# A change to a kernel

A Trainium2 kernel in raw Bass. Each change is traced through the code before it is run; then its result is given, and at the end why.

## The inputs

From the reference program:

~~~python
D_MODEL = 1024
BATCH = 1
SEQ = 256
DEPTH = 1
HEAD_DIM = 64
D_MIX = D_MODEL
MOBA_HEADS = 8
MOBA_BLOCK = 256
MOBA_TOPK = 3
DIFF_HEADS = 4
DIFF_V_DIM = 2 * HEAD_DIM
Q_BLOCK = 128
MOBA_W = MOBA_HEADS * HEAD_DIM
DIFF_QK_W = DIFF_HEADS * 2 * HEAD_DIM
DIFF_V_W = DIFF_HEADS * DIFF_V_DIM
PROJ_COLS = 3 * MOBA_W + 2 * DIFF_QK_W + DIFF_V_W
SPLITS = (MOBA_W, 2 * MOBA_W, 3 * MOBA_W, 3 * MOBA_W + DIFF_QK_W, 3 * MOBA_W + 2 * DIFF_QK_W)
PEER_HEADS = 8
PEER_N_KEYS = 128
PEER_N_EXPERTS = PEER_N_KEYS * PEER_N_KEYS
PEER_D_QUERY = 256
PEER_D_HALF = PEER_D_QUERY // 2
PEER_TOPK = 16
PEER_CHUNK = 128
RMS_EPS = 1e-6
kernel_name = 'hybrid_moba_diffattn_peer_layer'
_drawn_inputs = setup_inputs
def setup_inputs(seed: int = 0) -> dict:
    key = jax.random.key(seed)
    ks = jax.random.split(key, 13)
    f32 = jnp.float32
    def nrm(k, shape, scale):
        return jax.random.normal(k, shape, f32) * scale
    def gain(k, shape):
        return 1.0 + 0.02 * jax.random.normal(k, shape, f32)
    return {
        'x': nrm(ks[0], (BATCH, SEQ, D_MODEL), 1.0),
        'norm1_g': gain(ks[1], (DEPTH, D_MODEL)),
        'w_in': nrm(ks[2], (DEPTH, D_MODEL, PROJ_COLS), D_MODEL ** -0.5),
        'moba_qk_norm_g': gain(ks[3], (DEPTH, 2, HEAD_DIM)),
        'diff_qk_norm_g': gain(ks[4], (DEPTH, 2, HEAD_DIM)),
        'diff_lambda': nrm(ks[5], (DEPTH, 4, HEAD_DIM), 0.1),
        'diff_subln_g': gain(ks[6], (DEPTH, DIFF_V_DIM)),
        'w_out': nrm(ks[7], (DEPTH, D_MIX, D_MODEL), D_MIX ** -0.5),
        'norm2_g': gain(ks[8], (DEPTH, D_MODEL)),
        'peer_w_query': nrm(ks[9], (DEPTH, D_MODEL, PEER_HEADS * PEER_D_QUERY), D_MODEL ** -0.5),
        'peer_sub_keys': nrm(ks[10], (DEPTH, PEER_HEADS, 2, PEER_N_KEYS, PEER_D_HALF), PEER_D_HALF ** -0.5),
        'peer_u': nrm(ks[11], (DEPTH, PEER_N_EXPERTS, D_MODEL), D_MODEL ** -0.5),
        'peer_v': nrm(ks[12], (DEPTH, PEER_N_EXPERTS, D_MODEL), 0.3),
    }
def setup_inputs(seed=0):
    import zlib
    import numpy as np
    out = dict(_drawn_inputs(seed))
    spreads = {}
    factors = {'moba_qk_norm_g': 5.768, 'diff_qk_norm_g': 3.136, 'diff_subln_g': 3.366, 'norm2_g': 3.195}
    for name, (base, spread) in spreads.items():
        noise = np.random.default_rng([zlib.crc32(name.encode()), seed]).standard_normal(out[name].shape)
        drawn = base * np.exp(spread * noise) if base else spread * noise
        out[name] = __import__('jax').numpy.asarray(drawn.astype(out[name].dtype))
    for name, factor in factors.items():
        out[name] = (out[name] * factor).astype(out[name].dtype)
    return out
~~~

## The kernel

This version passes the check below. Parts that the changes do not touch are left out, as marked.

~~~python
import math
from contextlib import ExitStack
import concourse.bass as bass
from concourse import mybir
F32 = mybir.dt.float32
F32R = mybir.dt.float32r
U32 = mybir.dt.uint32
BF16 = mybir.dt.bfloat16
ALU = mybir.AluOpType
ACT = mybir.ActivationFunctionType
AX = mybir.AxisListType
P = 128
SEQ = 256
D = 1024
HALVES = SEQ // P
KD = D // P
HEAD = 64
MOBA_HEADS = 8
DIFF_HEADS = 4
COLS = 512
TOPK = 16
PEER_HEADS = 8
N_KEYS = 128
HP = PEER_HEADS * 2
EPS = 1e-6
LAM_INIT = 0.8 - 0.6 * math.exp(-0.3 * 0)
MASKED = -1.0e30
REMOVED = -3.0e38
W_LOADS = 4
W_PARTS = 3
CHUNK = 4 * COLS
PROJ_CHUNKS = 12
SBUF_END = 229344
CAND_ROWS = 17
BLOCK_ORDER = [3, 4, 0, 1, 5, 2]
QK_TURN = {0: 0, 1: 1, 2: 2, 3: 3}
QK_TENSOR = [2, 3, 0, 1]
INSTANCES = MOBA_HEADS + 2 * DIFF_HEADS
U_RING = 10
V_RING = 9
DIAG_RING = 8
GROUP = 4
LAG = 8
ADDED_ROWS = (245, 247, 249, 251, 253, 254)
UNITS = HALVES * PEER_HEADS
GATHERS = UNITS * TOPK
GROUPS = GATHERS // GROUP
UNIT_GROUPS = TOPK // GROUP
SBUF_X_GROUPS = 3
PROBS = 9
PROBS_BANK = [2, 2, 3, 5, 5, 0, 1, 0, 1]
MIXES_READY = {0: 1, 3: 2, 4: 3}
MIX_AFTER = {0: 0, 4: 1, 6: 4}
D_VALUES = [1, 5]
M_VALUES = [3, 9]
M_EXPS = [4, 12]
SK_BANK = [5, 7, 7, 5]
G1, G2, GQK, GSUB = 0, 8, 16, 20
N_GAINS = 21
def layer(nc, x, norm1_g, w_in, moba_g, diff_g, diff_lambda, subln_g, w_out, norm2_g, w_query, sub_keys,
          peer_u, peer_v, out):
    keep = ExitStack()
    base = (nc.sbuf_base + 31) // 32 * 32
    class Region:
        def __init__(self, at, end=None):
            self.at = at
            self.end = end
        def put(self, name, shape, dt=F32):
            t = nc.alloc_sbuf_tensor_at(name, shape, dt, offset=self.at)
            size = 2 if dt == BF16 else 4
            for n in shape[1:]:
                size *= n
            self.at += (size + 31) // 32 * 32
            assert self.end is None or self.at <= self.end
            return t
    whole = Region(base)
    ident = whole.put("ident", [P, P])
    gains = whole.put("gains", [P, N_GAINS])
    g2_row = whole.put("g2_row", [P, D])
# ... lines 80 to 82 left out
    tiny = {}
# ... lines 84 to 87 left out
        tiny[name] = whole.put("t_" + name, [P, n])
# ... lines 89 to 107 left out
    def block_of(size):
        at = whole.at
        whole.at += size
        assert whole.at <= SBUF_END
        return at
    K = 1024
# ... lines 114 to 138 left out
    squares = Region(sq_at).put("squares", [P, 2, COLS])
    skT = Region(skt_at).put("skT", [P, HP, N_KEYS])
    scaled = Region(scaled_at).put("scaled", [P, HALVES, D])
# ... lines 142 to 153 left out
    featT = [Region(normed_at).put("featT0", [P, KD, P]), Region(xn_at + 4 * K).put("featT1", [P, KD, P])]
# ... lines 155 to 166 left out
    with keep:
        xg = keep.enter_context(nc.psum_tensor("xg", [P, 2, COLS], F32))
        ps = [xg[:, 0, :], xg[:, 1, :]]
        ps += [keep.enter_context(nc.psum_tensor(f"bank{i}", [P, COLS], F32)) for i in range(2, 8)]
        def sem(name):
            return keep.enter_context(nc.semaphore(name))
        x_loaded = [sem(f"x_loaded{h}") for h in range(HALVES)]
        gains_loaded = sem("gains_loaded")
# ... lines 175 to 178 left out
        g2_loaded = sem("g2_loaded")
# ... lines 180 to 189 left out
        ssq_done = sem("ssq_done")
# ... lines 191 to 226 left out
        x2_done = sem("x2_done")
        rstd2_ready = sem("rstd2_ready")
        x2_scaled = sem("x2_scaled")
        featT_done = sem("featT_done")
        featT_ready = [sem("featT_ready_low"), sem("featT_ready_high")]
        xg_ready = sem("xg_ready")
# ... lines 233 to 236 left out
        scores_ready = sem("scores_ready")
# ... lines 238 to 246 left out
        y_ready = [sem(f"y_ready{h}") for h in range(HALVES)]
        def y_bank(h, c):
            return 6 + h - 2 * c
        def query_event(e):
            return divmod(e, HP)
        def multiplied(n):
            return n - sum(r < n for r in ADDED_ROWS)
        def need(eng, s, value):
            if not isinstance(value, int) or value > 0:
                eng.wait_ge(s, value)
        def w_source(j):
            if j >= PROJ_CHUNKS:
                kh, c = divmod(j - PROJ_CHUNKS, 2)
                m, kh = w_out, 1 - kh
            else:
                w, kh = divmod(j, 2)
                m, c = w_in, BLOCK_ORDER[w]
            return m[0, kh * COLS:(kh + 1) * COLS, c * COLS:(c + 1) * COLS].rearrange("(k p) n -> p k n", p=P)
        def instance(n):
            if n < MOBA_HEADS:
                return 0, n // 2, HEAD * (n % 2)
            i, j = divmod(n - MOBA_HEADS, 2)
            return 1, i, HEAD * j
        def batch(b):
            h, at = (0, b) if b < 4 else (1, b - 4)
            wide = 4 // (h + 1)
            pair, r = divmod(at, 2)
            diff = pair < DIFF_HEADS // wide
            first = MOBA_HEADS + 2 * wide * pair + r if diff else 2 * (wide * pair - DIFF_HEADS) + r
            return h, wide, diff, first
        def batch_bank(b):
            return b % 2 + (2 if b < 4 else 0)
        def columns(b):
            h, wide, _, first = batch(b)
            c = h * INSTANCES + first
            return slice(c, c + 2 * wide - 1, 2)
        def soft_cols(b):
            h, wide, _, _ = batch(b)
            return [slice(t * (h + 1) * P, (t + 1) * (h + 1) * P) for t in range(wide)]
        def normalise(eng, q):
            eng.tensor_tensor(normed[:, q % 2, :].rearrange("p (h d) -> p h d", d=HEAD),
                              qk_raw[:, q % 2, :].rearrange("p (h d) -> p h d", d=HEAD),
                              tiny["qk_rs"][:, 8 * q:8 * q + 8].unsqueeze(2).to_broadcast([P, 8, HEAD]), ALU.mult)\
               .then_inc(normed_ready, 1)
        def group_bank(w, h):
            return h + 2 if w == 0 else h
        block = keep.enter_context(nc.Block())
        @block.sync
        def _(sp):
            for h in range(HALVES):
                sp.dma_start(x_sb[:, h, :], x[0, h * P:(h + 1) * P, :]).then_inc(x_loaded[h], 16)
            for j in range(PROJ_CHUNKS + 4):
                if j >= W_LOADS:
                    sp.wait_ge(w_lo_done, j - W_LOADS + 1)
                sp.dma_start(w_raw[:, j % W_LOADS, :].rearrange("p (k n) -> p k n", k=4), w_source(j))\
                  .then_inc(w_loaded[j % W_LOADS], 16)
                if j == 0:
                    rows = [(G1, KD, norm1_g[0].rearrange("(r c) -> r c", c=P)), (G2, KD, norm2_g[0].rearrange("(r c) -> r c", c=P)),
                            (GSUB, 1, subln_g)]
                    for r, n, src in rows:
                        sp.dma_start(gain_rows[r:r + n, :], src).then_inc(gains_loaded, 16)
                    for r, src in ((GQK, moba_g[0]), (GQK + 2, diff_g[0])):
                        for c in range(2):
                            sp.dma_start(gain_rows[r:r + 2, c * HEAD:(c + 1) * HEAD], src).then_inc(gains_loaded, 16)
                    sp.dma_start(lam_in[:, :], diff_lambda.rearrange("a b c -> a (b c)").to_broadcast([P, 4 * HEAD]))\
                      .then_inc(lam_loaded, 16)
                if j == 3:
                    sp.dma_start(g2_row[:, :], norm2_g.to_broadcast([P, D])).then_inc(g2_loaded, 16)
                if j == 5:
                    sp.dma_start(sk_nat[:, :, :], sub_keys[0].rearrange("h a n d -> n (h a) d")).then_inc(sk_loaded, 16)
            def query_weights(i):
                sp.dma_start(wq[i][:, :, :], w_query[0, :, i * 256:(i + 1) * 256].rearrange("(k p) n -> p k n", p=P))\
                  .then_inc(wq_loaded[i], 16)
# ... lines 320 to 324 left out
            query_weights(3)
            sp.wait_ge(x2_done, 4)
            for i in range(4, PEER_HEADS):
                query_weights(i)
            sp.wait_ge(y_ready[0], 2)
            sp.dma_start(out[0, 0:P, :], y_rows[0][:, :]).then_inc(stored, 16)
            for c in range(2):
                sp.wait_ge(y_ready[1], c + 1)
                sp.dma_start(out[0, P:SEQ, c * COLS:(c + 1) * COLS], y_rows[1][:, c * COLS:(c + 1) * COLS]).then_inc(stored, 16)
            sp.wait_ge(stored, 16 * 3)
        @block.gpsimd
        def _(pool):
# ... lines 337 to 344 left out
            for h in range(MOBA_HEADS - 1, -1, -1):
                if h == 0:
                    pool.wait_ge(pool_step, 2 + MOBA_HEADS - 1)
                pool.tensor_scalar(bias_t[:, h, :], dist[:, :], 2.0 ** -(h + 1), None, ALU.mult).then_inc(pool_step, 1)
            pool.wait_ge(pool_step, 2 + MOBA_HEADS)
            pool.affine_select(out=bias_t[:, :, :], in_=bias_t[:, :, :], compare_op=ALU.is_ge, fill=MASKED,
# ... lines 351 to 358 left out
            def gather_u(n):
                u, s = divmod(n, TOPK)
                need(pool, u_used, n - U_RING + 1)
                pool.indirect_dma_start(u_rows[n % U_RING][:, :], None, peer_u[0],
                                        bass.IndirectOffsetOnAxis(ap=expert[:, u, s:s + 1], axis=0))\
                    .then_inc(u_landed[n % U_RING], 16)
            def gather_v(n):
                u, s = divmod(n, TOPK)
                if n - V_RING in ADDED_ROWS:
                    pool.wait_ge(v_added, ADDED_ROWS.index(n - V_RING) + 1)
                else:
                    need(pool, v_used, multiplied(n - V_RING + 1))
                pool.indirect_dma_start(v_rows[n % V_RING][:, :], None, peer_v[0],
                                        bass.IndirectOffsetOnAxis(ap=expert[:, u, s:s + 1], axis=0))\
                    .then_inc(v_landed[n % V_RING], 16)
# ... lines 374 to 391 left out
        def _(act):
            act.wait_ge(ident_ready, 1)
            act.activation(tiny["unused"][:, :], ident[:, 0:2], ACT.Sqrt)
            for h in range(HALVES):
                act.wait_ge(x_loaded[h], 16)
                act.activation(scaled[:, h, :], x_sb[:, h, :], ACT.Square, accum_out=tiny["ssq"][:, h:h + 1])\
                   .then_inc(ssq_done, 1)
            def w_upper(j):
                act.wait_ge(w_loaded[j % W_LOADS], 16 * (j // W_LOADS + 1))
                need(act, w_used, j - W_PARTS + 1)
                act.activation(w_hi[:, j % W_PARTS, :, :].rearrange("p k n -> p (k n)"), w_raw[:, j % W_LOADS, :], ACT.Copy)\
                   .then_inc(w_hi_done, 1)
# ... lines 404 to 406 left out
            act.wait_ge(gainsT_done, 1)
            act.activation(gains[:, :], ps[0][:, 0:N_GAINS], ACT.Copy).then_inc(gains_ready, 1)
            act.wait_ge(gains_ready, 1)
            act.activation(gains[:, GQK:GQK + 3:2], gains[:, GQK:GQK + 3:2], ACT.Copy, scale=HEAD ** -0.5)\
# ... lines 411 to 422 left out
            def group_copy(w, h):
                if h == 0:
                    act.wait_ge(proj_done, w + 1)
                else:
                    act.wait_ge(w_used, 2 * w + 2)
                if w in QK_TURN:
                    need(act, normed_ready, 2 * QK_TURN[w] + h - 1)
                    to = qk_raw[:, h, :]
                else:
                    to = v_sb[:, 5 - w, h, :]
                act.activation(to, ps[group_bank(w, h)][:, :], ACT.Copy).then_inc(copied, 1)
            def qkT_evac(q):
                b, h = QK_TENSOR[q // 2], q % 2
                act.wait_ge(qkT_done, q + 1)
                to = qt[h][:, b // 2, :, :] if b % 2 == 0 else kt[:, b // 2, :, h * P:(h + 1) * P]
                act.activation(to, ps[4 + h][:, :].rearrange("p (b t) -> p b t", b=4), ACT.Copy,
                               scale=gains[:, GQK + b:GQK + b + 1]).then_inc(qkT_ready, 1)
            def skT_evac(j):
                act.wait_ge(skT_done, j + 1)
                act.activation(skT[:, 4 * j:4 * j + 4, :], ps[SK_BANK[j]][:, :].rearrange("p (a n) -> p a n", a=4), ACT.Copy)\
                   .then_inc(skT_ready, 1)
            def exponentials(b):
                h, wide, diff, first = batch(b)
                act.wait_ge(nmax_ready, b + 1)
                for t, cols in enumerate(soft_cols(b)):
                    c = h * INSTANCES + first + 2 * t
                    ins = act.activation(soft[:, b % 4, cols], soft[:, b % 4, cols], ACT.Exp,
                                         bias=tiny["nmax"][:, c:c + 1], accum_out=tiny["sums"][:, c:c + 1])
                ins.then_inc(exp_done, 1)
            def probs_evac(s):
                act.wait_ge(probsT_done, s + 1)
                need(act, values_done, s - 1)
                act.activation(probsT[:, s % 2, :], ps[PROBS_BANK[s]][:, :], ACT.Copy).then_inc(probsT_ready, 1)
            def d_squares(h):
                act.wait_ge(values_done, D_VALUES[h])
                act.activation(scaled[:, h, 0:COLS], ps[7][:, :], ACT.Square).then_inc(d_sq_done, 1)
            def d_deviation(h):
                act.wait_ge(d_ms_ready, h + 1)
                act.activation(tiny["d_sd"][:, 4 * h:4 * h + 4], tiny["d_ms"][:, 4 * h:4 * h + 4], ACT.Sqrt).then_inc(d_sd_ready, 1)
            def mixT_evac(h, kh):
                act.wait_ge(mixT_done, 2 * h + 2 - kh)
                act.activation(mixT[h][:, 4 * kh:4 * kh + 4, :].rearrange("p k t -> p (k t)"), ps[5 + 2 * kh][:, :], ACT.Copy,
                               scale=gains[:, GSUB:GSUB + 1] if kh else 1.0).then_inc(mixT_ready, 1)
            for j in range(PROJ_CHUNKS):
                w = j // 2
# ... lines 468 to 478 left out
                if turn is not None:
                    need(act, qk_ms_ready, turn)
                    act.wait_ge(copied, 2 * w)
                    act.activation(squares[:, :, :].rearrange("p a b -> p (a b)"), qk_raw[:, :, :].rearrange("p a b -> p (a b)"),
                                   ACT.Square).then_inc(sq_done, 1)
                    cols = slice(16 * turn, 16 * turn + 16)
                    act.wait_ge(qk_ms_ready, turn + 1)
                    act.activation(tiny["qk_sd"][:, cols], tiny["qk_ms"][:, cols], ACT.Sqrt).then_inc(qk_sd_ready, 1)
                if j == 5:
                    qkT_evac(2)
# ... lines 489 to 503 left out
            d_deviation(0)
            group_copy(5, 0)
            probs_evac(1)
            probs_evac(2)
            mixT_evac(0, 1)
            mixT_evac(0, 0)
            def x2_squares(h):
                for c in range(2):
                    act.wait_ge(x2_done, 2 * h + c + 1)
                    act.activation(scaled[:, h, c * COLS:(c + 1) * COLS], ps[y_bank(h, c)][:, :], ACT.Square,
                                   accum_out=tiny["ssq2"][:, 2 * h + c:2 * h + c + 1]).then_inc(ssq_done, 1)
            def x2_deviation(h):
                act.wait_ge(ms_ready, h + 2)
                act.activation(tiny["sd2"][:, h:h + 1], tiny["ms2"][:, h:h + 1], ACT.Sqrt).then_inc(sd_ready, 1)
            def x2_scale(h, cs):
                act.wait_ge(rstd2_ready, h + 1)
                for c in cs:
                    act.activation(scaled[:, h, c * COLS:(c + 1) * COLS], ps[y_bank(h, c)][:, :], ACT.Copy,
                                   scale=tiny["rstd2"][:, h:h + 1]).then_inc(x2_scaled, 1)
            def feat_evac(h, quad):
                act.wait_ge(featT_done, 2 * h + quad + 1)
                for k in range(4 * quad, 4 * quad + 4):
                    ins = act.activation(featT[h][:, k, :], ps[2 + quad][:, (k % 4) * P:(k % 4 + 1) * P],
                                         ACT.Copy, scale=gains[:, G2 + k:G2 + k + 1])
                ins.then_inc(featT_ready[0], 1)
            def scores_evac(e):
                h, hp = query_event(e)
                act.wait_ge(scores_done, e + 1)
                i, a = divmod(hp, 2)
                if h == 0:
                    need(act, expert_ready, i - 3)
                to = (scores0[:, i % 4, a, :], scores1[:, i, a, :])[h]
                act.activation(to, ps[2 + e % 2][:, 0:P], ACT.Copy).then_inc(scores_ready, 1)
            def query_evac(e):
                act.wait_ge(query_done, e + 1)
                if e >= 2:
                    act.wait_ge(scores_done, e - 1)
                act.activation(qT[:, e % 2, :], ps[2 + e % 2][:, 0:P], ACT.Copy).then_inc(query_ready, 1)
            x2_squares(0)
            x2_deviation(0)
            x2_scale(0, (1,))
            skT_evac(0)
            feat_evac(0, 0)
            skT_evac(1)
            query_evac(0)
            query_evac(1)
            scores_evac(0)
            scores_evac(1)
            exponentials(4)
            exponentials(5)
            act.wait_ge(late_v_done, 1)
            act.activation(v_sb[:, 0, 1, :], ps[5][:, :], ACT.Copy).then_inc(copied, 1)
            query_evac(2)
            query_evac(3)
            scores_evac(2)
# ... lines 559 to 569 left out
            def gate_exp(u):
                act.wait_ge(gexp_in, u + 1)
                act.activation(gexp[:, u, :], gexp[:, u, :], ACT.Exp).then_inc(gexp_done, 1)
            def gelu(g):
                u, s = divmod(g * GROUP, TOPK)
                act.wait_ge(u_used, (g + 1) * GROUP)
                act.activation(h_gelu[:, u % 4, s:s + GROUP], h_dot[:, u % 4, s:s + GROUP], ACT.Gelu).then_inc(gelu_done, 1)
            def diagonal(n):
                u, s = divmod(n, TOPK)
                m = multiplied(n)
                need(act, v_used, m - DIAG_RING + 1)
                act.activation(diag[:, m % DIAG_RING, :], ident[:, :], ACT.Copy, scale=act_w[:, u % 4, s:s + 1])\
                   .then_inc(diag_ready, 1)
# ... lines 583 to 587 left out
            act.wait_ge(probsT_ready, PROBS)
            act.wait_ge(xg_ready, 1)
            for c in range(2):
                act.activation(xg[:, c, :], scaled[:, 0, c * COLS:(c + 1) * COLS], ACT.Copy).then_inc(xg_in_psum, 1)
            d_squares(1)
            d_deviation(1)
            for g in range(GROUPS + 1):
                if g < GROUPS:
                    gelu(g)
                if g == 11:
                    x2_deviation(1)
                if g == 13:
                    x2_scale(1, (0, 1))
                if g:
                    act.wait_ge(act_ready, g)
                    for n in range((g - 1) * GROUP, g * GROUP):
                        if n not in ADDED_ROWS:
                            diagonal(n)
                        if n == 9:
                            mixT_evac(1, 1)
                            mixT_evac(1, 0)
                        if n == 25:
                            x2_squares(1)
                        if n == 56:
                            feat_evac(1, 0)
                            feat_evac(1, 1)
                        u, at = divmod(n - 2, TOPK)
                        if u == 0:
                            if at == 4:
# ... lines 617 to 647 left out
        def _(dve):
            steps = [0]
            def mark(ins):
                steps[0] += 1
                ins.then_inc(dve_step, 1)
                return steps[0]
            def link(ins):
                dve.wait_ge(dve_step, mark(ins))
            dve.wait_ge(ssq_done, 2)
            dve.tensor_scalar(tiny["ms"][:, :], tiny["ssq"][:, :], 1.0 / D, EPS, ALU.mult, ALU.add).then_inc(ms_ready, 1)
            dve.wait_ge(sd_ready, 1)
            link(dve.reciprocal(tiny["rstd"][:, :], tiny["sd"][:, :]))
# ... lines 660 to 662 left out
            def w_rest(j):
                dve.wait_ge(w_hi_done, j + 1)
                dve.tensor_tensor(w_lo[:, j % W_PARTS, :, :].rearrange("p k n -> p (k n)"), w_raw[:, j % W_LOADS, :],
                                  w_hi[:, j % W_PARTS, :, :].rearrange("p k n -> p (k n)").bitcast(F32), ALU.subtract)\
                   .then_inc(w_lo_done, 1)
# ... lines 668 to 682 left out
            def bias_and_max(b):
                h, wide, diff, first = batch(b)
                dve.wait_ge(logits_done, b + 1)
                logits, to = ps[batch_bank(b)][:, :], soft[:, b % 4, :]
                logits, shaped = (a.rearrange("p (i k) -> p i k", i=wide) for a in (logits, to))
                head = first - MOBA_HEADS - b % 2 + 1 if diff else first
                table = bias_t[:, head:head + 2 * wide - 1:2, P - h * P:SEQ]
                link(dve.tensor_tensor(shaped, logits, table, ALU.add))
                dve.tensor_reduce(tiny["nmax"][:, columns(b)], shaped, AX.X, ALU.max, negate=True).then_inc(nmax_ready, 1)
# ... lines 692 to 710 left out
            def d_mean(h):
                dve.wait_ge(d_sq_done, h + 1)
                link(dve.tensor_reduce(tiny["d_ss"][:, 4 * h:4 * h + 4], scaled[:, h, 0:COLS].rearrange("p (h d) -> p h d", d=P),
                                       AX.X, ALU.add))
                dve.tensor_scalar(tiny["d_ms"][:, 4 * h:4 * h + 4], tiny["d_ss"][:, 4 * h:4 * h + 4], 1.0 / P, EPS,
                                  ALU.mult, ALU.add).then_inc(d_ms_ready, 1)
            def d_scale(h):
                dve.wait_ge(d_sd_ready, h + 1)
                link(dve.reciprocal(tiny["d_rs"][:, 4 * h:4 * h + 4], tiny["d_sd"][:, 4 * h:4 * h + 4]))
                dve.tensor_tensor(scaled[:, h, COLS:D].rearrange("p (h d) -> p h d", d=P),
                                  ps[7][:, :].rearrange("p (h d) -> p h d", d=P),
                                  tiny["d_rs"][:, 4 * h:4 * h + 4].unsqueeze(2).to_broadcast([P, DIFF_HEADS, P]),
                                  ALU.mult).then_inc(mix_ready, 1)
            def moba_scale(h):
                c = h * INSTANCES
                dve.wait_ge(exp_done, M_EXPS[h])
                link(dve.reciprocal(tiny["rsum"][:, c:c + MOBA_HEADS], tiny["sums"][:, c:c + MOBA_HEADS]))
                dve.wait_ge(values_done, M_VALUES[h])
                dve.tensor_tensor(scaled[:, h, 0:COLS].rearrange("p (h d) -> p h d", d=HEAD),
                                  ps[5][:, :].rearrange("p (h d) -> p h d", d=HEAD),
                                  tiny["rsum"][:, c:c + MOBA_HEADS].unsqueeze(2).to_broadcast([P, MOBA_HEADS, HEAD]),
                                  ALU.mult).then_inc(mix_ready, 1)
            for j in range(PROJ_CHUNKS):
                w = j // 2
# ... lines 735 to 769 left out
            def x2_mean(h):
                dve.wait_ge(ssq_done, 2 + 2 * h + 2)
                link(dve.tensor_tensor(tiny["ssq2s"][:, h:h + 1], tiny["ssq2"][:, 2 * h:2 * h + 1],
                                       tiny["ssq2"][:, 2 * h + 1:2 * h + 2], ALU.add))
                dve.tensor_scalar(tiny["ms2"][:, h:h + 1], tiny["ssq2s"][:, h:h + 1], 1.0 / D, EPS, ALU.mult, ALU.add)\
                   .then_inc(ms_ready, 1)
            def x2_rstd(h):
                dve.wait_ge(sd_ready, h + 2)
                dve.reciprocal(tiny["rstd2"][:, h:h + 1], tiny["sd2"][:, h:h + 1]).then_inc(rstd2_ready, 1)
            x2_mean(0)
            x2_rstd(0)
            dve.wait_ge(rstd2_ready, 1)
            dve.tensor_scalar(scaled[:, 0, 0:COLS], ps[y_bank(0, 0)][:, :], tiny["rstd2"][:, 0:1], None, ALU.mult)\
               .then_inc(x2_scaled, 1)
            dve.wait_ge(featT_done, 2)
            for k in range(4, KD):
                ins = dve.tensor_scalar(featT[0][:, k, :], ps[3][:, (k % 4) * P:(k % 4 + 1) * P], gains[:, G2 + k:G2 + k + 1],
                                        None, ALU.mult)
            ins.then_inc(featT_ready[1], 1)
            bias_and_max(4)
            bias_and_max(5)
            dve.wait_ge(g2_loaded, 16)
            dve.tensor_tensor(scaled[:, 0, :], scaled[:, 0, :], g2_row[:, :], ALU.mult).then_inc(xg_ready, 1)
            def top_keys(u):
                h, i = divmod(u, PEER_HEADS)
                r2 = u % 2
                dve.wait_ge(scores_ready, HP * h + 2 * i + 2)
                score = [(scores0[:, i % 4, a, :], scores1[:, i, a, :])[h] for a in range(2)]
                at, last = [0, 0], 0
                for r in range(2):
                    top = slice(8 * r, 8 * r + 8)
                    for a in range(2):
                        if r:
                            dve.wait_ge(dve_step, at[a])
                        at[a] = mark(dve.max(key_val[:, r2, a, top], score[a]))
                    for a in range(2):
                        dve.wait_ge(dve_step, at[a])
                        last = mark(dve.max_index(key_idx[:, r2, a, top], key_val[:, r2, a, top], score[a]))
                        if r == 0:
                            at[a] = mark(dve.match_replace(score[a], key_val[:, r2, a, top], score[a], REMOVED))
                return last
# ... lines 811 to 825 left out
            def experts(u):
# ... lines 827 to 841 left out
                dve.scalar_tensor_tensor(expert[:, u, :], pair_idx[:, 0, :], float(N_KEYS), pair_idx[:, 1, :],
                                         ALU.mult, ALU.add).then_inc(expert_ready, 1)
            keys_at, positions_at = [0] * UNITS, [0] * UNITS
            def route(u, part):
                if part == 0:
                    keys_at[u] = top_keys(u)
                elif part == 1:
                    positions_at[u] = top_candidates(u, keys_at[u])
                else:
                    dve.wait_ge(dve_step, positions_at[u])
                    experts(u)
                    dve.tensor_tensor(gexp[:, u, :], best[:, u % 2, :], best[:, u % 2, 0:1].to_broadcast([P, TOPK]),
                                      ALU.subtract).then_inc(gexp_in, 1)
            def dots(g):
                x_of = scaled[:, 0, :] if g < SBUF_X_GROUPS else xg[:, :, :].rearrange("p c n -> p (c n)")
                for n in range(g * GROUP, (g + 1) * GROUP):
                    u, s = divmod(n, TOPK)
                    row = u_rows[n % U_RING]
                    dve.wait_ge(u_landed[n % U_RING], 16 * (n // U_RING + 1))
                    dve.tensor_tensor_reduce(out=row[:, :], in0=row[:, :], in1=x_of, scale=1.0, scalar=0.0,
                                             op0=ALU.mult, op1=ALU.add, accum_out=h_dot[:, u % 4, s:s + 1])\
                       .then_inc(u_used, 1)
            def weights(g):
                u, s = divmod(g * GROUP, TOPK)
                if g % UNIT_GROUPS == 0:
                    dve.wait_ge(gexp_done, u + 1)
                    link(dve.tensor_reduce(gsum[:, 0, u:u + 1], gexp[:, u, :], AX.X, ALU.add))
                    link(dve.reciprocal(gsum[:, 1, u:u + 1], gsum[:, 0, u:u + 1]))
                    link(dve.tensor_scalar(gate[:, u % 2, :], gexp[:, u, :], gsum[:, 1, u:u + 1], None, ALU.mult))
                dve.wait_ge(gelu_done, g + 1)
                dve.tensor_tensor(act_w[:, u % 4, s:s + GROUP], h_gelu[:, u % 4, s:s + GROUP],
                                  gate[:, u % 2, s:s + GROUP], ALU.mult).then_inc(act_ready, 1)
            dve.wait_ge(iota_ready, 1)
            for part in range(3):
# ... lines 876 to 881 left out
            bias_and_max(9)
            dve.wait_ge(xg_ready, 1)
            for g in range(GROUPS):
                if g == SBUF_X_GROUPS:
                    dve.wait_ge(xg_in_psum, 2)
                if g == GROUPS // 2:
                    dve.wait_ge(x2_scaled, 4)
                    dve.tensor_tensor(xg[:, :, :].rearrange("p c n -> p (c n)"), scaled[:, 1, :], g2_row[:, :], ALU.mult)\
                       .then_inc(xg_ready, 1)
                    dve.wait_ge(xg_ready, 2)
                dots(g)
                if g == 0:
                    route(1, 0)
                    bias_and_max(10)
                    bias_and_max(11)
# ... lines 897 to 902 left out
                    route(1, 2)
                    d_scale(1)
                if g == 2:
                    moba_scale(1)
                if g == 10:
                    x2_mean(1)
                if g == 12:
                    x2_rstd(1)
                u, at = divmod(g - 2, UNIT_GROUPS)
                if 0 < u and at < 3 and u + 2 < UNITS:
                    route(u + 2, at)
                if g == 4:
                    route(2, 0)
# ... lines 916 to 919 left out
            for k, n in enumerate(ADDED_ROWS):
# ... lines 921 to 924 left out
                if k == 0:
                    dve.tensor_scalar(added[:, :], row, weight, None, ALU.mult).then_inc(v_added, 1)
                else:
                    dve.wait_ge(v_added, k)
                    dve.scalar_tensor_tensor(added[:, :], row, weight, added[:, :], ALU.mult, ALU.add).then_inc(v_added, 1)
            dve.wait_ge(v_added, len(ADDED_ROWS))
            dve.wait_ge(v_used, multiplied(GATHERS))
            for c in range(2):
                cols = slice(c * COLS, (c + 1) * COLS)
                dve.tensor_tensor(y_rows[1][:, cols], ps[y_bank(1, c)][:, :], added[:, cols], ALU.add).then_inc(y_ready[1], 1)
        @block.tensor
        def _(pe):
# ... lines 937 to 939 left out
            for pair in range(4):
                for i in range(2):
                    k = 2 * pair + i
                    for h in range(HALVES):
                        ins = pe.transpose(ps[4 + pair][:, i * SEQ + h * P:i * SEQ + (h + 1) * P],
                                           scaled[:, h, k * P:(k + 1) * P], ident[:, :])
                ins.then_inc(xnT_done, 1)
                if pair == 1:
                    pe.wait_ge(gains_loaded, 16 * 7)
                    pe.transpose(ps[0][:, 0:N_GAINS], gain_rows[:, :], ident[0:N_GAINS, 0:N_GAINS]).then_inc(gainsT_done, 1)
            def chunk_products(j, h, bank):
                kh = j % 2
                for k in range(4):
                    for n, (a, b) in enumerate(((xn_hi, w_hi), (xn_hi, w_lo), (xn_lo, w_hi))):
                        ins = mm(ps[bank][:, :], a[:, 4 * kh + k, h * P:(h + 1) * P], b[:, j % W_PARTS, k, :],
                                 start=kh == 0 and k == 0 and n == 0, stop=kh == 1 and k == 3 and n == 2)
                return ins
            def qk_transposes(q):
                pe.wait_ge(normed_ready, q + 1)
                for b in range(4):
                    ins = pe.transpose(ps[4 + q % 2][:, b * P:(b + 1) * P], normed[:, q % 2, b * P:(b + 1) * P], ident[:, :])
                ins.then_inc(qkT_done, 1)
            def key_transposes(j):
                for i in range(4):
                    ins = pe.transpose(ps[SK_BANK[j]][:, i * P:(i + 1) * P], sk_nat[:, 4 * j + i, :], ident[:, :])
                ins.then_inc(skT_done, 1)
            def logits(b):
                h, wide, diff, first = batch(b)
                for t, cols in enumerate(soft_cols(b)):
                    kind, blk, r = instance(first + 2 * t)
                    rows = slice(r, r + HEAD)
                    ins = mm(ps[batch_bank(b)][:, cols], qt[h][rows, kind, blk, :], kt[rows, kind, blk, 0:(h + 1) * P],
                             start=True, stop=True)
                ins.then_inc(logits_done, 1)
            def mixed_transposes(s):
                pe.wait_ge(mixed_ready, MIXES_READY[s])
                for t in range(4):
                    ins = pe.transpose(ps[PROBS_BANK[s]][:, t * P:(t + 1) * P], mixed[:, t * P:(t + 1) * P], ident[:, :])
                ins.then_inc(probsT_done, 1)
            def soft_transposes(s, b):
                pe.wait_ge(exp_done, b + 1)
                for t in range(4):
                    ins = pe.transpose(ps[PROBS_BANK[s]][:, t * P:(t + 1) * P], soft[:, b % 4, t * P:(t + 1) * P], ident[:, :])
                ins.then_inc(probsT_done, 1)
            def values(s, b):
                h, wide, diff, first = batch(b)
                pe.wait_ge(probsT_ready, s + 1)
                kind, bank, width = (1, 7, P) if diff else (0, 5, HEAD)
                for t in range(wide):
                    i = (first - MOBA_HEADS) // 2 + t if diff else first + 2 * t
                    cols = slice(i * width, (i + 1) * width)
                    for kc in range(h + 1):
                        at = (t * (h + 1) + kc) * P
                        ins = mm(ps[bank][:, cols], probsT[:, s % 2, at:at + P], v_sb[:, kind, kc, cols],
                                 start=kc == 0, stop=kc == h)
                ins.then_inc(values_done, 1)
            for j in range(PROJ_CHUNKS):
                w, kh = divmod(j, 2)
                pe.wait_ge(w_hi_done if j < 2 else w_lo_done, j + 1)
                if j < 2:
                    for n in range(3):
                        if n == 1:
                            pe.wait_ge(w_lo_done, j + 1)
                        for k in range(4):
                            if k % 2 == 0 and n != 1:
                                pe.wait_ge((xn_hi_done, None, xn_lo_done)[n], 2 * kh + k // 2 + 1)
                            for h in range(HALVES):
                                a, b = (xn_hi, xn_hi, xn_lo)[n], (w_hi, w_lo, w_hi)[n]
# ... lines 1008 to 1046 left out
            def x_into(h, c):
                mm(ps[y_bank(h, c)][:, :], ident[:, :], x_sb[:, h, c * COLS:(c + 1) * COLS], start=True, stop=False)
            def mix_transposes(h, kh):
                pe.wait_ge(mix_ready, 2 * h + 2 - kh)
                for k in range(4 * kh, 4 * kh + 4):
                    ins = pe.transpose(ps[5 + 2 * kh][:, (k % 4) * P:(k % 4 + 1) * P], scaled[:, h, k * P:(k + 1) * P], ident[:, :])
                ins.then_inc(mixT_done, 1)
            def out_product(h, c, kh, k):
                j = PROJ_CHUNKS + 2 * (1 - kh) + c
                if h == 0 and k == 0:
                    pe.wait_ge(w_loaded[j % W_LOADS], 16 * (j // W_LOADS + 1))
                if k == 0 and c == 0:
                    pe.wait_ge(mixT_ready, 2 * h + 2 - kh)
                last = kh == 0 and k == 3
                ins = mm(ps[y_bank(h, c)][:, :], mixT[h][:, 4 * kh + k, :], w_raw[:, j % W_LOADS, k * COLS:(k + 1) * COLS],
                         start=False, stop=last)
                if last:
                    ins.then_inc(x2_done, 1)
            x_into(0, 0)
            mix_transposes(0, 1)
# ... lines 1067 to 1073 left out
            mix_transposes(0, 0)
            for k in range(4):
                out_product(0, 1, 1, k)
            for c in range(2):
                for k in range(4):
                    out_product(0, c, 0, k)
            def x2_transposes(h):
                pe.wait_ge(x2_scaled, 2 * h + 2)
                for k in range(KD):
                    ins = pe.transpose(ps[2 + k // 4][:, (k % 4) * P:(k % 4 + 1) * P], scaled[:, h, k * P:(k + 1) * P],
                                       ident[:, :])
                    if k % 4 == 3:
                        ins.then_inc(featT_done, 1)
            def key_scores(e):
                h, hp = query_event(e)
                pe.wait_ge(query_ready, e + 1)
                mm(ps[2 + e % 2][:, 0:P], qT[:, e % 2, :], skT[:, hp, :], start=True, stop=True).then_inc(scores_done, 1)
            def query(e):
                h, hp = query_event(e)
                i, c = divmod(hp, 2)
                if c == 0:
                    pe.wait_ge(wq_loaded[i], 16)
                if e >= 2:
                    pe.wait_ge(scores_ready, e - 1)
                for k in range(KD):
                    if e == 0 and k % 4 == 0:
                        pe.wait_ge(featT_ready[k // 4], 1)
                    ins = mm(ps[2 + e % 2][:, 0:P], wq[i][:, k, c * P:(c + 1) * P], featT[h][:, k, :],
                             start=k == 0, stop=k == KD - 1)
                ins.then_inc(query_done, 1)
            def head_queries(i):
                query(2 * i)
                query(2 * i + 1)
                key_scores(2 * i)
                key_scores(2 * i + 1)
            pe.wait_ge(sk_loaded, 16)
            key_transposes(0)
            key_transposes(1)
            logits(4)
            logits(5)
            x2_transposes(0)
            head_queries(0)
            pe.wait_ge(skT_ready, 1)
            chunk_products(PROJ_CHUNKS - 2, 1, 5)
            chunk_products(PROJ_CHUNKS - 1, 1, 5).then_inc(late_v_done, 1)
            pe.wait_ge(nmax_ready, 5)
            logits(6)
            pe.wait_ge(nmax_ready, 6)
            logits(7)
# ... lines 1123 to 1154 left out
            def out_step(step):
                if step == 0:
                    x_into(1, 0)
                elif step < 5:
                    out_product(1, 0, 1, step - 1)
                elif step == 5:
                    pe.wait_ge(mixT_ready, 4)
                    x_into(1, 1)
                elif step < 10:
                    out_product(1, 1, 1, step - 6)
                else:
                    out_product(1, (step - 10) // 4, 0, (step - 10) % 4)
            for n in range(GATHERS):
# ... lines 1168 to 1185 left out
                    out_step(n - 11)
                if 16 <= n <= 22:
                    for step in range(2 * n - 27, min(2 * n - 25, 18)):
                        out_step(step)
                if n == 52:
                    pe.wait_ge(scores_ready, 12)
                    x2_transposes(1)
                if n == 57:
                    pe.wait_ge(featT_ready[0], 3)
                if n == 4:
                    query(4)
                if n == 6:
                    query(5)
                if n == 7:
                    key_scores(4)
# ... lines 1201 to 1218 left out
_INS = ['x', 'norm1_g', 'w_in', 'moba_qk_norm_g', 'diff_qk_norm_g', 'diff_lambda', 'diff_subln_g', 'w_out', 'norm2_g',
        'peer_w_query', 'peer_sub_keys', 'peer_u', 'peer_v']
def kernel(**inputs):
# ... lines 1222 to 1227 left out
    for name in _INS:
        a = _np.ascontiguousarray(inputs[name])
        arrays[f"in_{name}_dram"] = a
        args.append(nc.dram_tensor(f"in_{name}_dram", a.shape, _mybir.dt.from_np(a.dtype), kind="ExternalInput").ap())
    args.append(nc.dram_tensor("out_0_dram", (1, SEQ, D), _mybir.dt.float32, kind="ExternalOutput").ap())
# ... lines 1233 to 1236 left out
~~~

## The check

Each version is built for the chip and then run in the instruction-level simulator with its race detector on. The run must end, and the outputs must be finite and agree with the reference within bounds. A version can fail by a data race, a semaphore race, a deadlock, NaN or inf, wrong values, a read of memory that it has not written, or a refusal by the build. The simulator fills memory that was never written with NaN and refuses most reads of bytes that still belong to an earlier tile.

## Change 1, to the kernel above

~~~diff
--- before.py
+++ after.py
@@ -55,8 +55,8 @@
 M_VALUES = [3, 9]
 M_EXPS = [4, 12]
 SK_BANK = [5, 7, 7, 5]
-G1, G2, GQK, GSUB = 0, 8, 16, 20
-N_GAINS = 21
+G1, GQK, GSUB = 0, 8, 12
+N_GAINS = 13
 def layer(nc, x, norm1_g, w_in, moba_g, diff_g, diff_lambda, subln_g, w_out, norm2_g, w_query, sub_keys,
           peer_u, peer_v, out):
     keep = ExitStack()
@@ -301,8 +301,7 @@
                 sp.dma_start(w_raw[:, j % W_LOADS, :].rearrange("p (k n) -> p k n", k=4), w_source(j))\
                   .then_inc(w_loaded[j % W_LOADS], 16)
                 if j == 0:
-                    rows = [(G1, KD, norm1_g[0].rearrange("(r c) -> r c", c=P)), (G2, KD, norm2_g[0].rearrange("(r c) -> r c", c=P)),
-                            (GSUB, 1, subln_g)]
+                    rows = [(G1, KD, norm1_g[0].rearrange("(r c) -> r c", c=P)), (GSUB, 1, subln_g)]
                     for r, n, src in rows:
                         sp.dma_start(gain_rows[r:r + n, :], src).then_inc(gains_loaded, 16)
                     for r, src in ((GQK, moba_g[0]), (GQK + 2, diff_g[0])):
@@ -507,48 +506,42 @@
             probs_evac(2)
             mixT_evac(0, 1)
             mixT_evac(0, 0)
-            def x2_squares(h):
-                for c in range(2):
-                    act.wait_ge(x2_done, 2 * h + c + 1)
-                    act.activation(scaled[:, h, c * COLS:(c + 1) * COLS], ps[y_bank(h, c)][:, :], ACT.Square,
-                                   accum_out=tiny["ssq2"][:, 2 * h + c:2 * h + c + 1]).then_inc(ssq_done, 1)
+            def x2_squares(h, c):
+                act.wait_ge(x2_done if h else x2_scaled, 2 * h + c + 1)
+                unread = scaled[:, 1, c * COLS:(c + 1) * COLS] if h else squares[:, c, :]
+                act.activation(unread, ps[y_bank(h, c)][:, :], ACT.Square,
+                               accum_out=tiny["ssq2"][:, 2 * h + c:2 * h + c + 1]).then_inc(ssq_done, 1)
             def x2_deviation(h):
                 act.wait_ge(ms_ready, h + 2)
                 act.activation(tiny["sd2"][:, h:h + 1], tiny["ms2"][:, h:h + 1], ACT.Sqrt).then_inc(sd_ready, 1)
-            def x2_scale(h, cs):
-                act.wait_ge(rstd2_ready, h + 1)
-                for c in cs:
-                    act.activation(scaled[:, h, c * COLS:(c + 1) * COLS], ps[y_bank(h, c)][:, :], ACT.Copy,
-                                   scale=tiny["rstd2"][:, h:h + 1]).then_inc(x2_scaled, 1)
             def feat_evac(h, quad):
                 act.wait_ge(featT_done, 2 * h + quad + 1)
-                for k in range(4 * quad, 4 * quad + 4):
-                    ins = act.activation(featT[h][:, k, :], ps[2 + quad][:, (k % 4) * P:(k % 4 + 1) * P],
-                                         ACT.Copy, scale=gains[:, G2 + k:G2 + k + 1])
-                ins.then_inc(featT_ready[0], 1)
+                act.activation(featT[h][:, 4 * quad:4 * quad + 4, :].rearrange("p k t -> p (k t)"), ps[2 + quad][:, :],
+                               ACT.Copy).then_inc(featT_ready[0], 1)
             def scores_evac(e):
                 h, hp = query_event(e)
                 act.wait_ge(scores_done, e + 1)
+                act.wait_ge(rstd2_ready, h + 1)
                 i, a = divmod(hp, 2)
                 if h == 0:
                     need(act, expert_ready, i - 3)
                 to = (scores0[:, i % 4, a, :], scores1[:, i, a, :])[h]
-                act.activation(to, ps[2 + e % 2][:, 0:P], ACT.Copy).then_inc(scores_ready, 1)
+                act.activation(to, ps[2 + e % 2][:, 0:P], ACT.Copy, scale=tiny["rstd2"][:, h:h + 1]).then_inc(scores_ready, 1)
             def query_evac(e):
                 act.wait_ge(query_done, e + 1)
                 if e >= 2:
                     act.wait_ge(scores_done, e - 1)
                 act.activation(qT[:, e % 2, :], ps[2 + e % 2][:, 0:P], ACT.Copy).then_inc(query_ready, 1)
-            x2_squares(0)
+            x2_squares(0, 0)
+            feat_evac(0, 0)
+            skT_evac(0)
+            x2_squares(0, 1)
             x2_deviation(0)
-            x2_scale(0, (1,))
-            skT_evac(0)
-            feat_evac(0, 0)
-            skT_evac(1)
             query_evac(0)
             query_evac(1)
             scores_evac(0)
             scores_evac(1)
+            skT_evac(1)
             exponentials(4)
             exponentials(5)
             act.wait_ge(late_v_done, 1)
@@ -596,8 +589,6 @@
                     gelu(g)
                 if g == 11:
                     x2_deviation(1)
-                if g == 13:
-                    x2_scale(1, (0, 1))
                 if g:
                     act.wait_ge(act_ready, g)
                     for n in range((g - 1) * GROUP, g * GROUP):
@@ -607,7 +598,8 @@
                             mixT_evac(1, 1)
                             mixT_evac(1, 0)
                         if n == 25:
-                            x2_squares(1)
+                            x2_squares(1, 0)
+                            x2_squares(1, 1)
                         if n == 56:
                             feat_evac(1, 0)
                             feat_evac(1, 1)
@@ -776,20 +768,23 @@
             def x2_rstd(h):
                 dve.wait_ge(sd_ready, h + 2)
                 dve.reciprocal(tiny["rstd2"][:, h:h + 1], tiny["sd2"][:, h:h + 1]).then_inc(rstd2_ready, 1)
+            def x2_gain(h, c):
+                dve.wait_ge(x2_done, 2 * h + c + 1)
+                if h:
+                    dve.wait_ge(ssq_done, 2 + 2 * h + c + 1)
+                cols = slice(c * COLS, (c + 1) * COLS)
+                dve.tensor_tensor(scaled[:, h, cols], ps[y_bank(h, c)][:, :], g2_row[:, cols], ALU.mult).then_inc(x2_scaled, 1)
+            dve.wait_ge(g2_loaded, 16)
+            x2_gain(0, 0)
+            x2_gain(0, 1)
+            dve.wait_ge(featT_done, 2)
+            dve.tensor_copy(featT[0][:, 4:KD, :].rearrange("p k t -> p (k t)"), ps[3][:, :]).then_inc(featT_ready[1], 1)
             x2_mean(0)
             x2_rstd(0)
-            dve.wait_ge(rstd2_ready, 1)
-            dve.tensor_scalar(scaled[:, 0, 0:COLS], ps[y_bank(0, 0)][:, :], tiny["rstd2"][:, 0:1], None, ALU.mult)\
-               .then_inc(x2_scaled, 1)
-            dve.wait_ge(featT_done, 2)
-            for k in range(4, KD):
-                ins = dve.tensor_scalar(featT[0][:, k, :], ps[3][:, (k % 4) * P:(k % 4 + 1) * P], gains[:, G2 + k:G2 + k + 1],
-                                        None, ALU.mult)
-            ins.then_inc(featT_ready[1], 1)
             bias_and_max(4)
             bias_and_max(5)
-            dve.wait_ge(g2_loaded, 16)
-            dve.tensor_tensor(scaled[:, 0, :], scaled[:, 0, :], g2_row[:, :], ALU.mult).then_inc(xg_ready, 1)
+            dve.wait_ge(rstd2_ready, 1)
+            dve.tensor_scalar(scaled[:, 0, :], scaled[:, 0, :], tiny["rstd2"][:, 0:1], None, ALU.mult).then_inc(xg_ready, 1)
             def top_keys(u):
                 h, i = divmod(u, PEER_HEADS)
                 r2 = u % 2
@@ -886,8 +881,9 @@
                     dve.wait_ge(xg_in_psum, 2)
                 if g == GROUPS // 2:
                     dve.wait_ge(x2_scaled, 4)
-                    dve.tensor_tensor(xg[:, :, :].rearrange("p c n -> p (c n)"), scaled[:, 1, :], g2_row[:, :], ALU.mult)\
-                       .then_inc(xg_ready, 1)
+                    dve.wait_ge(rstd2_ready, 2)
+                    dve.tensor_scalar(xg[:, :, :].rearrange("p c n -> p (c n)"), scaled[:, 1, :], tiny["rstd2"][:, 1:2], None,
+                                      ALU.mult).then_inc(xg_ready, 1)
                     dve.wait_ge(xg_ready, 2)
                 dots(g)
                 if g == 0:
@@ -906,6 +902,8 @@
                     moba_scale(1)
                 if g == 10:
                     x2_mean(1)
+                    x2_gain(1, 0)
+                    x2_gain(1, 1)
                 if g == 12:
                     x2_rstd(1)
                 u, at = divmod(g - 2, UNIT_GROUPS)
@@ -945,7 +943,7 @@
                                            scaled[:, h, k * P:(k + 1) * P], ident[:, :])
                 ins.then_inc(xnT_done, 1)
                 if pair == 1:
-                    pe.wait_ge(gains_loaded, 16 * 7)
+                    pe.wait_ge(gains_loaded, 16 * 6)
                     pe.transpose(ps[0][:, 0:N_GAINS], gain_rows[:, :], ident[0:N_GAINS, 0:N_GAINS]).then_inc(gainsT_done, 1)
             def chunk_products(j, h, bank):
                 kh = j % 2
@@ -1077,13 +1075,12 @@
             for c in range(2):
                 for k in range(4):
                     out_product(0, c, 0, k)
-            def x2_transposes(h):
-                pe.wait_ge(x2_scaled, 2 * h + 2)
-                for k in range(KD):
-                    ins = pe.transpose(ps[2 + k // 4][:, (k % 4) * P:(k % 4 + 1) * P], scaled[:, h, k * P:(k + 1) * P],
+            def x2_transposes(h, quad):
+                pe.wait_ge(x2_scaled, 2 * h + quad + 1)
+                for k in range(4 * quad, 4 * quad + 4):
+                    ins = pe.transpose(ps[2 + quad][:, (k % 4) * P:(k % 4 + 1) * P], scaled[:, h, k * P:(k + 1) * P],
                                        ident[:, :])
-                    if k % 4 == 3:
-                        ins.then_inc(featT_done, 1)
+                ins.then_inc(featT_done, 1)
             def key_scores(e):
                 h, hp = query_event(e)
                 pe.wait_ge(query_ready, e + 1)
@@ -1106,13 +1103,14 @@
                 query(2 * i + 1)
                 key_scores(2 * i)
                 key_scores(2 * i + 1)
+            x2_transposes(0, 0)
             pe.wait_ge(sk_loaded, 16)
             key_transposes(0)
-            key_transposes(1)
+            x2_transposes(0, 1)
             logits(4)
             logits(5)
-            x2_transposes(0)
             head_queries(0)
+            key_transposes(1)
             pe.wait_ge(skT_ready, 1)
             chunk_products(PROJ_CHUNKS - 2, 1, 5)
             chunk_products(PROJ_CHUNKS - 1, 1, 5).then_inc(late_v_done, 1)
@@ -1189,7 +1187,8 @@
                         out_step(step)
                 if n == 52:
                     pe.wait_ge(scores_ready, 12)
-                    x2_transposes(1)
+                    x2_transposes(1, 0)
+                    x2_transposes(1, 1)
                 if n == 57:
                     pe.wait_ge(featT_ready[0], 3)
                 if n == 4:
~~~

### Trace

**1. The diff, hunk by hunk.**
- Constants: G2 goes, GQK=8, GSUB=12, N_GAINS=13.
- SP: one gain DMA fewer on `gains_loaded`.
- ACT: `x2_squares(h, c)` writes `squares` for half 0; `x2_scale` goes; `feat_evac` is one plain copy; `scores_evac` scales by `rstd2`; `skT_evac(1)` moves later.
- ACT loop: `x2_scale` at g=13 goes; squares at n=25 become two calls.
- DVE: new `x2_gain` (banks 6, 4, 7, 5, `scaled`, `x2_scaled`); `tensor_copy` of bank 3; `rstd2` multiplies instead of gain multiplies.
- PE: gains wait 16*6; `x2_transposes(h, quad)`; `key_transposes(1)` after `head_queries(0)`.

**2. Gains.** Rows 0-7 are norm1, 8-9 moba, 10-11 diff, 12 subln: 13 rows, all written, the four GQK rows by two column halves. The DMAs are 2 + 4 = 6, so `pe.wait_ge(gains_loaded, 16 * 6)` is exactly the total. The transpose uses `ident[0:13, 0:13]` and ACT copies 13 columns. `GQK:GQK+3:2` selects 8 and 10, the moba q and diff q rows. No printed line still uses G2.

**3. Is the arithmetic the same?** The old features were x2·rstd·g2, transposed. The new ones are x2·g2; rstd is a per-token factor and query and key products are linear. `key_scores` puts tokens on output partitions, because `qT` is the stationary operand, so `scale=tiny["rstd2"][:, h:h + 1]` is per token. For the dots, `scaled[:, 0, :]` is multiplied by rstd2 before `xg_ready`, and half 1 at g=32. Each path applies g2 once and rstd once.

**4. Half 0, DVE and ACT on banks 6 and 4.** `y_bank(0,0)=6`, `y_bank(0,1)=4`. DVE waits `x2_done` 1, reads bank 6, writes `scaled[:, 0, 0:512]`, raises `x2_scaled` to 1; then bank 4, to 2. ACT waits `x2_scaled` 1 before reading bank 6 and 2 before bank 4. Could DVE and ACT share a bank at once? While ACT is in bank 6, DVE is in bank 4, then bank 3. PE may still be writing bank 4 while DVE reads 6; a different bank.

Does `x2_gain` overwrite `scaled` while `mix_transposes(0, ...)` reads it? The final products carrying `x2_done` follow a wait for `mixT_ready` 2, which ACT raises after `mixT_done`.

**5. The new dump in `squares`.** Its earlier reader is the DVE mean, and ACT waited `qk_ms_ready, turn + 1` on each turn. Its size is [P, 2, 512] and each call writes 512 columns. What else lies at `sq_at` is in lines left out, so no overlap can be read off. Row gathers depend on `expert_ready`, hence on scores that ACT writes after both dumps; the early `wq` addresses and waits are not printed.

**6. Half 0, PE.** `x2_transposes(0, 0)` now runs first, waiting for `x2_scaled` 1 and writing bank 2. Bank 2 last held probs 1, bank 3 probs 2. The `mixT_ready` 2 wait leads back through `mix_ready` 2, `M_VALUES[0]=3` and `probsT_ready` 3, so both are evacuated. `key_transposes(0)` writes bank 5, which the same wait shows ACT has emptied. `x2_transposes(0, 1)` waits 2 and writes bank 3. `query(0)` writes bank 2 after `featT_ready[0]` 1, and waits `featT_ready[1]` 1 at k=4; so `query(1)` into bank 3 follows DVE's copy.

**7. Does the opening sequence lock?** ACT order: squares 0 (`x2_scaled` 1), feat (`featT_done` 1), skT 0 (`skT_done` 1), squares 1 (`x2_scaled` 2), deviation (`ms_ready` 2), queries, scores. DVE order: gains, `featT_done` 2, copy, mean (`ssq_done` 4), rstd (`sd_ready` 2). PE reaches `featT_done` 2 needing only `x2_scaled` 2 and sk data. The mean then gets ssq 2+2=4, raises `ms_ready` to 2, ACT answers `sd_ready` 2, and `rstd2_ready` 1 frees `scores_evac(0)`. The chain runs forward.

**8. `key_transposes(1)` moved.** It writes bank 7, emptied with `mixT_ready`. `key_scores(0)` and `(1)` need `skT` 0 and 1, evacuated by `skT_evac(0)` ahead of `query_evac(0)` in ACT's strict FIFO, as the PSUM page of the Trainium skill states. `skT_evac(1)` waits `skT_done` 2, raised after `key_scores(1)`, which does not wait for that evacuation. `chunk_products(..., 5)` waits `skT_ready` 1, the evacuation of bank 5. Later key transposes are not printed; any wait on `exp_done` 5 or later ACT work still implies `skT_evac(1)`.

**9. In-place multiply of `scaled[:, 0, :]`.** Is PE still reading it? DVE already waited `featT_done` 2, raised by the last transpose. That also implies `x2_scaled` 2, so DVE's own writes have landed. `rstd2_ready` 1 covers the scalar, meeting the Vector page's warning that the DRAIN alone does not protect a same-engine read after write.

**10. Half 1.** At n=25 ACT waits `x2_done` 3, then 4, reads banks 7 and 5, and dumps to `scaled[:, 1, :]`, raising `ssq_done` to 5 and 6. DVE at g=10 waits 6 in `x2_mean`, then `x2_gain(1, c)` waits `x2_done` 3+c and `ssq_done` 5+c. The bank reads and both writes of `scaled[:, 1, :]` are therefore ordered. PE's `out_step` ends by n=22; half 1's V products start at n=128 and depend on weights DVE makes later. `x2_scaled` reaches 3 and 4, matching the waits at n=52. ACT's deviation at g=11 needs `ms_ready` 3 from DVE g=10, and DVE g=12 needs `sd_ready` 3. `scores_evac` of half 1 needs `rstd2_ready` 2, from g=12, long before featT of half 1 at n=56.

`feat_evac(1, 0)` and `(1, 1)` raise `featT_ready[0]` to 3, which n=57 expects. At g=32 DVE waits `x2_scaled` 4 and `rstd2_ready` 2.

**11. Removed waits and legality.** `x2_scale` held `rstd2_ready`; that now sits in `scores_evac` and before both DVE multiplies. Each DVE instruction has one PSUM tensor input at most, and PSUM writes stay fp32. The merged copies cover 512 contiguous columns, one bank.

**12. Weighing.** No printed line yields a fault. The riskiest new access is the dump into `squares`, whose neighbours are unseen; its earlier reader is closed by `act.wait_ge(qk_ms_ready, turn + 1)`. The next, DVE and ACT on one y bank, is closed by `x2_scaled` for half 0 and `ssq_done` for half 1. The forecast is that the version passes.

Verdict before the run: it passes the check (chance of passing: 83 in 100).

### Result

The version passed the check. It also gave the right result on a Trainium2 chip.

## Why change 1 passed

A near version failed with a data race:

~~~text
PsumBankConflict: PSUM bank conflict (core 0): Activation READ(bank6) and the earlier DVE READ(bank6) both use PSUM bank 6, partitions 0-31, and nothing orders them: the earlier instruction is DVE instruction #71 and engine Activation is only synchronized with DVE instructions through #70.
Prior Instruction I-3593 : DVE TensorTensor wait:S[x2_done]>=1 out=[dt.float32@scaled_107_set:[[2048, 128], [1, 512]]] in=[dt.float32@bank6_set:[[512, 128], [1, 512]], dt.float32@g2_row_51_set:[[1024, 128], [1, 512]]] op=AluOpType.mult  update:S[x2_scaled]++1
[cut]
~~~

From that version to this one (the hunks that bear on the fault; 2 others are left out):

~~~diff
--- before.py
+++ after.py
@@ -508,5 +508,5 @@
             mixT_evac(0, 0)
             def x2_squares(h, c):
-                act.wait_ge(x2_done, 2 * h + c + 1)
+                act.wait_ge(x2_done if h else x2_scaled, 2 * h + c + 1)
                 unread = scaled[:, 1, c * COLS:(c + 1) * COLS] if h else squares[:, c, :]
                 act.activation(unread, ps[y_bank(h, c)][:, :], ACT.Square,
@@ -517,7 +517,6 @@
             def feat_evac(h, quad):
                 act.wait_ge(featT_done, 2 * h + quad + 1)
-                of = 2 if (h, quad) == (0, 1) else 0
-                act.activation(featT[h][:, 4 * quad + of:4 * quad + 4, :].rearrange("p k t -> p (k t)"),
-                               ps[2 + quad][:, of * P:COLS], ACT.Copy).then_inc(featT_ready[0], 1)
+                act.activation(featT[h][:, 4 * quad:4 * quad + 4, :].rearrange("p k t -> p (k t)"), ps[2 + quad][:, :],
+                               ACT.Copy).then_inc(featT_ready[0], 1)
             def scores_evac(e):
                 h, hp = query_event(e)
@@ -536,5 +535,4 @@
             x2_squares(0, 0)
             feat_evac(0, 0)
-            feat_evac(0, 1)
             skT_evac(0)
             x2_squares(0, 1)
@@ -773,4 +771,6 @@
             def x2_gain(h, c):
                 dve.wait_ge(x2_done, 2 * h + c + 1)
+                if h:
+                    dve.wait_ge(ssq_done, 2 + 2 * h + c + 1)
                 cols = slice(c * COLS, (c + 1) * COLS)
                 dve.tensor_tensor(scaled[:, h, cols], ps[y_bank(h, c)][:, :], g2_row[:, cols], ALU.mult).then_inc(x2_scaled, 1)
@@ -779,5 +779,5 @@
             x2_gain(0, 1)
             dve.wait_ge(featT_done, 2)
-            dve.tensor_copy(featT[0][:, 4:6, :].rearrange("p k t -> p (k t)"), ps[3][:, 0:2 * P]).then_inc(featT_ready[1], 1)
+            dve.tensor_copy(featT[0][:, 4:KD, :].rearrange("p k t -> p (k t)"), ps[3][:, :]).then_inc(featT_ready[1], 1)
             x2_mean(0)
             x2_rstd(0)
~~~

The change could most easily have broken where DVE and ACT each read the same PSUM y bank. In half 0, `x2_gain(0, 0)` reads bank 6 after `x2_done` 1, and `x2_squares(0, 0)` reads bank 6 too. The line that keeps it right is `act.wait_ge(x2_done if h else x2_scaled, 2 * h + c + 1)`: `x2_scaled` is incremented by DVE's own read, so ACT enters bank 6 only after that read has completed, and bank 4 only after the second.

The near version waited `x2_done` on both engines. Its message names that pair: ACT READ(bank6) against DVE READ(bank6), DVE #71, with ACT synchronized only through #70. The PSUM page of the Trainium skill states the rule: two engines on one bank and quadrant collide, reads against reads included; the message agrees.

The near version also let ACT's `feat_evac(0, 1)` and DVE's `tensor_copy` both read bank 3 after `featT_done` 2, likely a second conflict (not run). Here DVE alone copies bank 3.

In half 1, `x2_mean(1)` already waits `ssq_done` 6 ahead of `x2_gain(1, c)`, so the added `if h` wait (5, then 6) repeats an order the queue has.

The trace in hindsight. The forecast was right. Step 4 decided it: it paired DVE and ACT on banks 6 and 4 and closed them with `x2_scaled` 1 and 2, on bank 6 the order the near version lacked. Step 6 gave bank 3 to DVE's copy alone. Recounted: 6 gain DMAs, `ssq_done` 4 and 6, `x2_scaled` 3 and 4, `featT_ready[0]` 3, last `out_step` at n=22. Step 5 rested on left-out lines for what else lies at `sq_at`, and steps 6 and 8 partly on unseen probability and later key-transpose code; the pass settles those doubts for the simulator, and the right chip result is reported separately.

To carry over. When a change makes ScalarE and VectorE both read one PSUM bank and quadrant, check that one engine waits on a semaphore raised by the other's read, or on one that leads back to that read, since a shared wait on the producing matmul leaves the two reads unordered.
